# A change to a kernel

A Trainium2 kernel in Tile. Each change is traced through the code before it is run; then its result is given, and at the end why.

## The inputs

From the reference program:

~~~python
D_MODEL = 1024
BATCH = 1
SEQ = 256
DEPTH = 1
GRID_W = 64
CTX_LEN = 256
MIX_WIDTH = D_MODEL // 2
HEAD_DIM = 64
GQA_HEADS = MIX_WIDTH // HEAD_DIM
GQA_KV_HEADS = GQA_HEADS // 4
NA_HEADS = MIX_WIDTH // HEAD_DIM
NA_WIN_ROWS = 8
NA_WIN_COLS = 16
FOURIER_WIDTH = MIX_WIDTH
FOURIER_GROUPS = 4
FOURIER_GROUP_DIM = FOURIER_WIDTH // FOURIER_GROUPS
CONV_WIDTH = MIX_WIDTH
CONV_KERNEL = 31
N_BRANCHES = 4
N_EXPERTS = 16
N_EXPERT_GROUPS = 4
EXPERTS_PER_GROUP = N_EXPERTS // N_EXPERT_GROUPS
TOP_K = 2
EXPERT_FF = D_MODEL // 2
Q_BLOCK = 128
ROPE_THETA = 10000.0
EPS = 1e-6
ATTN_SCALE = HEAD_DIM ** -0.5
GQA_Q_WIDTH = GQA_HEADS * HEAD_DIM
GQA_KV_WIDTH = GQA_KV_HEADS * HEAD_DIM
NA_WIDTH = NA_HEADS * HEAD_DIM
PROJ_SIZES = (GQA_Q_WIDTH, GQA_KV_WIDTH, GQA_KV_WIDTH, NA_WIDTH, NA_WIDTH, NA_WIDTH,
              FOURIER_WIDTH, 2 * CONV_WIDTH, N_BRANCHES * D_MODEL)
PROJ_SPLITS = tuple(int(v) for v in np.cumsum(PROJ_SIZES)[:-1])
def setup_inputs(seed: int = 0) -> dict:
    key = jax.random.key(seed)
    ks = jax.random.split(key, 22)
    D = D_MODEL
    def nrm(k, shape, std):
        return jax.random.normal(k, shape, jnp.float32) * std
    return {
        "x": nrm(ks[0], (BATCH, SEQ, D), 1.0),
        "c": nrm(ks[1], (BATCH, D), 1.0),
        "ctx": nrm(ks[2], (BATCH, CTX_LEN, D), 1.0),
        "c_ctx": nrm(ks[3], (D,), 1.0),
        "w_mod": nrm(ks[4], (DEPTH, D, 6 * D), 0.5 * D ** -0.5),
        "b_mod": nrm(ks[5], (DEPTH, 6 * D), 0.02),
        "norm1_g": 1.0 + nrm(ks[6], (DEPTH, D), 0.02),
        "norm2_g": 1.0 + nrm(ks[7], (DEPTH, D), 0.02),
        "w_in": nrm(ks[8], (DEPTH, D, IN_WIDTH), D ** -0.5),
        "q_norm_g": 1.0 + nrm(ks[9], (DEPTH, HEAD_DIM), 0.02),
        "k_norm_g": 1.0 + nrm(ks[10], (DEPTH, HEAD_DIM), 0.02),
        "na_rpb": nrm(ks[11], (DEPTH, NA_HEADS, 2 * NA_WIN_ROWS - 1, 2 * NA_WIN_COLS - 1), 0.02),
        "conv_w": nrm(ks[12], (DEPTH, CONV_KERNEL, CONV_WIDTH), CONV_KERNEL ** -0.5),
        "conv_b": nrm(ks[13], (DEPTH, CONV_WIDTH), 0.01),
        "conv_norm_g": 1.0 + nrm(ks[14], (DEPTH, CONV_WIDTH), 0.02),
        "w_branch": nrm(ks[15], (DEPTH, N_BRANCHES, MIX_WIDTH, D), MIX_WIDTH ** -0.5),
        "w_out": nrm(ks[16], (DEPTH, D, D), D ** -0.5),
        "w_router": nrm(ks[17], (D, N_EXPERTS), D ** -0.5),
        "router_bias": nrm(ks[18], (N_EXPERTS,), 0.01),
        "w_expert_gu": nrm(ks[19], (DEPTH, N_EXPERTS, D, 2 * EXPERT_FF), D ** -0.5),
        "w_expert_down": nrm(ks[20], (DEPTH, N_EXPERTS, EXPERT_FF, D), EXPERT_FF ** -0.5),
        "final_norm_g": 1.0 + nrm(ks[21], (D,), 0.02),
    }
def setup_inputs(seed=0):
    import zlib
    import numpy as np
    out = dict(_drawn_inputs(seed))
    spreads = {}
    factors = {'norm1_g': 5.516,
     'q_norm_g': 5.938,
     'k_norm_g': 8.0,
     'na_rpb': 64.0,
     'conv_b': 28.343,
     'conv_norm_g': 38.879,
     'final_norm_g': 7.511,
     'norm2_g': 7.797,
     'router_bias': 3.606}
    for name, (base, spread) in spreads.items():
        noise = np.random.default_rng([zlib.crc32(name.encode()), seed]).standard_normal(out[name].shape)
        drawn = base * np.exp(spread * noise) if base else spread * noise
        out[name] = __import__('jax').numpy.asarray(drawn.astype(out[name].dtype))
    for name, factor in factors.items():
        out[name] = (out[name] * factor).astype(out[name].dtype)
    return out
~~~

## The kernel

This version passes the check below. Parts that the changes do not touch are left out, as marked.

~~~python
from contextlib import ExitStack
import numpy as np
import concourse.bass as bass
import concourse.tile as tile
from concourse import mybir
from concourse._compat import with_exitstack
F32 = mybir.dt.float32
F32R = mybir.dt.float32r
I32 = mybir.dt.int32
BF16 = mybir.dt.bfloat16
AF = mybir.ActivationFunctionType
ALU = mybir.AluOpType
AX = mybir.AxisListType
ET = mybir.EngineType
PSUM = bass.MemoryType.PSUM
P = 128
D = 1024
S = 256
NK = D // P
NT = S // P
HD = 64
NH = 8
MIX = 512
IN_W = 7936
NE = 16
FF = 512
CAP = 64
KC = 31
EPS = 1e-6
GRID_W = 64
NEG = -1.0e30
_PK = {}
# ... lines 33 to 40 left out
PKW = _off
@with_exitstack
def mixer_moe(ctx: ExitStack, tc: tile.TileContext, A, out, dbg=None):
    nc = tc.nc
    V, SC, G, PE = nc.vector, nc.scalar, nc.gpsimd, nc.tensor
    def dump(name, ap):
        if dbg is not None and name in dbg:
            nc.gpsimd.dma_start(dbg[name], ap)
    N_W, N_H = 4, 9
    cp = ctx.enter_context(tc.tile_pool(name="cp", bufs=1))
    small = ctx.enter_context(tc.tile_pool(name="small", bufs=4))
    wp = ctx.enter_context(tc.tile_pool(name="wp", bufs=N_W))
    hp = ctx.enter_context(tc.tile_pool(name="hp", bufs=N_H))
    banks = {}
    def set_banks(stack, name, **n):
        banks["pool"] = stack.enter_context(tc.tile_pool(name=name, bufs=1, space=PSUM))
        banks["n"] = n
    def pt(tag, name):
        return banks["pool"].tile([P, 512], F32, tag=tag, bufs=banks["n"][tag], name=name)
    def mm_t(name):
        return pt("mm", name)
    def sc_t(name):
        return pt("sc", name)
    def tr_t(name):
        return pt("tr", name)
    def o_t(name):
        return pt("o", name)
    pk = cp.tile([P, PKW], F32, name="pk")
    nc.scalar.dma_start(pk, A["pk"])
    def pks(n):
        o, w = _PK[n]
        return pk[:, o : o + w]
# ... lines 73 to 75 left out
    xs = cp.tile([P, NT, D], F32, name="xs")
    nc.scalar.dma_start(xs, A["x"].rearrange("(t p) d -> p t d", p=P))
    g1c = cp.tile([P, NK], F32, name="g1c")
    a1 = cp.tile([P, NK, 2], F32, name="a1")
    sh1 = cp.tile([P, NK, 2], F32, name="sh1")
    a2 = cp.tile([P, NK], F32, name="a2")
    sh2 = cp.tile([P, NK], F32, name="sh2")
    crow = cp.tile([P, NE], F32, name="crow")
    G2 = [cp.tile([P, 512], F32, name=f"G2_{i}") for i in range(2)]
    def rstd_of(dst, ssum, n, cols):
        G.tensor_scalar(dst, ssum, 1.0 / n, EPS, op0=ALU.mult, op1=ALU.add)
        G.tensor_tensor(dst, dst, mhalf[:, 0:1].to_broadcast([P, cols]) if cols > 2 else mhalf[:, :cols], op=ALU.pow)
    rp = ctx.enter_context(tc.tile_pool(name="rp", bufs=1))
    ident16 = rp.tile([P, P], BF16, name="ident16")
# ... lines 90 to 92 left out
    hl = phase_a.enter_context(tc.tile_pool(name="hl", bufs=6))
    mp = phase_a.enter_context(tc.tile_pool(name="mp", bufs=1))
    wr2 = mp.tile([P, NK, NE], F32, name="wr2")
    tri16 = mp.tile([P, P], BF16, name="tri16")
    ones16 = mp.tile([P, P], BF16, name="ones16")
    G.tensor_copy(tri16, pks("tri"))
    G.tensor_copy(ones16, ones)
    def big(name, dt=F32):
        return hp.tile([P, 2048], dt, tag="h", name=name)
    def t4(name, shape):
        n = int(np.prod(shape[1:]))
        t = mp.tile([P, 1152], F32, tag="t4", bufs=4, name=name)[:, :n]
        return t if len(shape) == 2 else t.rearrange("p (a b) -> p a b", a=shape[1])
    def t2(name, shape=(P, 512)):
        t = mp.tile([P, 512], F32, tag="t2", bufs=7, name=name)
        if len(shape) == 2:
            return t
        if len(shape) == 3:
            return t.rearrange("p (a b) -> p a b", a=shape[1])
        return t.rearrange("p (a b c) -> p a b c", a=shape[1], b=shape[2])
    cc = pks("cc").rearrange("p (k r) -> p k r", r=2)
    cth = small.tile([P, NK, 2], F32, name="cth", tag="cth", bufs=1)
    SC.activation(cth, cc, AF.Tanh, scale=0.5)
    csil = mp.tile([P, NK, 32], F32, name="csil")
    V.memset(csil, 0.0)
    V.scalar_tensor_tensor(cth, cth, 1.0, cc, op0=ALU.add, op1=ALU.mult)
    V.tensor_scalar_mul(csil[:, :, 0:2], cth, 0.5)
    bm = pks("bm").rearrange("p (s j b) -> p s j b", s=3, j=4)
    def mod_set(s, out):
        acc = pt("md", f"mod{s}")
        for k in range(NK):
            wm = wp.tile([P, 2048], F32, tag="w", name=f"wm{s}_{k}")
            nc.sync.dma_start(wm, A["w_mod"][k * P : (k + 1) * P, 2048 * s : 2048 * (s + 1)])
            for j in range(4):
                PE.matmul(acc[32 * j : 32 * j + 32, :], csil[:, k, :], wm[:, 512 * j : 512 * (j + 1)],
                          start=(k == 0), stop=(k == NK - 1))
            yield
        m = t2(f"m{s}")
        for h in range(2):
            (V.tensor_copy if h else SC.copy)(m[:, 256 * h : 256 * h + 256], acc[:, 256 * h : 256 * h + 256])
        t = tr_t(f"mt_{s}")
        for b in range(4):
            PE.transpose(t[:, 128 * b : 128 * (b + 1)], m[:, 128 * b : 128 * (b + 1)], ident)
        mt = small.tile([P, 4, 4, 2], F32, name=f"mc_{s}", tag="mc", bufs=2)
        V.tensor_tensor(mt.rearrange("p j b r -> p b j r"), t.rearrange("p (b j r) -> p b j r", b=4, j=4)[:, :, :, 0:2],
                        bm[:, s].rearrange("p j b -> p b j").unsqueeze(3).to_broadcast([P, 4, 4, 2]), op=ALU.add)
        out.append(mt)
    def mod_vec(i, dst):
        acc = mp.tile([P, D], F32, name=f"acc{i}", tag="macc", bufs=1)
        for k2 in range(NK // 2):
            wm = wp.tile([P, 2, D], F32, tag="w", name=f"wv{i}_{k2}")
            nc.sync.dma_start(wm, A["w_mod"][2 * P * k2 : 2 * P * (k2 + 1), D * i : D * (i + 1)]
                              .rearrange("(k p) n -> p k n", p=P))
            for k in (2 * k2, 2 * k2 + 1):
                for j in range(2):
                    s = slice(512 * j, 512 * j + 512)
                    if k == 0:
                        V.tensor_scalar_mul(acc[:, s], wm[:, k % 2, s], csil[:, k, 0:1])
                    else:
                        V.scalar_tensor_tensor(acc[:, s], wm[:, k % 2, s], csil[:, k, 0:1], acc[:, s],
                                               op0=ALU.mult, op1=ALU.add)
                yield
        t = pt("md", f"mt_{i}")
        for b in range(NK):
            PE.matmul(t[:, 2 * b : 2 * b + 2], acc[:, P * b : P * (b + 1)], ones[:, 0:2], start=True, stop=True)
        V.tensor_tensor(dst, t[:, : 2 * NK].rearrange("p (b r) -> p b r", r=2)[:, :, 0],
                        pks("bm")[:, NK * i : NK * (i + 1)], op=ALU.add)
    def row_of(t, col, m=P):
        for b in range(4):
            PE.matmul(t[:, P * b : P * (b + 1)], col[:, b : b + 1].to_broadcast([P, m]), ident, start=True, stop=True)
    def turned_norm(src, dst, xT, name):
        ssum = small.tile([P, NT], F32, name=f"ss{name}", tag="ss")
        for t in range(NT):
            SC.activation(xT[:, 1024 * t : 1024 * (t + 1)], src[:, t, :], AF.Square, accum_out=ssum[:, t : t + 1])
        rstd = small.tile([P, NT], F32, name=f"rs{name}", tag="rs")
        rstd_of(rstd, ssum, D, NT)
        for t in range(NT):
            V.tensor_scalar_mul(dst[:, t, :], src[:, t, :], rstd[:, t : t + 1])
        for kk in range(4):
            tp = tr_t(f"xtr{name}{kk}")
            for k2 in range(2):
                for t in range(NT):
                    PE.transpose(tp[:, 256 * k2 + 128 * t : 256 * k2 + 128 * (t + 1)],
                                 dst[:, t, (2 * kk + k2) * P : (2 * kk + k2 + 1) * P], ident)
            (SC.copy if kk % 2 else V.tensor_copy)(xT[:, 512 * kk : 512 * (kk + 1)], tp)
        return xT.rearrange("p (k t) -> p k t", k=NK)
    H = []
    def modulated(xT, r, name):
        hi = big(f"hhi{name}", F32R).rearrange("p (k t) -> p k t", k=NK)
        lo = big(f"hlo{name}", F32R).rearrange("p (k t) -> p k t", k=NK)
        for k in range(NK):
            f = xT[:, k, :]
# ... lines 185 to 202 left out
    def side_work():
        for every, first, steps, g in list(aside):
            if n_prod[0] >= first and n_prod[0] % every == 0:
                for _ in range(steps):
                    if next(g, "end") == "end":
                        aside[:] = [a for a in aside if a[3] is not g]
                        break
    def stream(src, kt, name, sub=V.tensor_tensor):
        raw = wp.tile([P, 2048], F32, tag="w", name=f"w_{name}")
        n = 2048 // kt
        nc.sync.dma_start(raw.rearrange("p (k n) -> p k n", k=kt), src.rearrange("(k p) n -> p k n", p=P))
        ws = []
        for q in range(2):
            s = slice(1024 * q, 1024 * (q + 1))
            w = [hl.tile([P, 1024], F32R, tag="hl", name=f"w{c}_{name}{q}") for c in "hl"]
            SC.copy(w[0], raw[:, s])
            sub(w[1], raw[:, s], w[0].bitcast(F32), op=ALU.subtract)
            ws.append([v.rearrange("p (k n) -> p k n", n=n) for v in w])
        return ws
    def product(src, kt, targets, name, ws=None):
        ws = ws or stream(src, kt, name)
        for dst, f in targets:
            for k in range(kt):
                w = ws[2 * k // kt]
                for wi, xi in ((0, 0), (0, 1), (1, 0)):
                    a, b = f(k, w[wi][:, k % (kt // 2), :], xi)
                    PE.matmul(dst, a, b, start=(k == 0 and wi + xi == 0), stop=(k == kt - 1 and wi == 1))
        n_prod[0] += 1
        side_work()
    def tok_major(X, t):
        return lambda k, w, xi: (X[xi][:, k, 128 * t : 128 * (t + 1)], w)
    def ch_major(X, ct):
        return lambda k, w, xi: (w[:, 128 * ct : 128 * (ct + 1)], X[xi][:, k, :])
    def in_cols(c0, name, kind, rs=(0,), ws=None):
        accs = [mm_t(f"{name}_{r}") for r in rs]
        targets = [(a[:, 256 * i : 256 * (i + 1)], kind(H[r], i)) for a, r in zip(accs, rs) for i in range(2)]
        product(A["w_in"][:, c0 : c0 + 256], NK, targets, name, ws)
        return accs
    def halves(acc):
        return acc.rearrange("p (c q) -> p c q", c=2)
    ws0 = stream(A["w_in"][:, :256], NK, "gq0", G.tensor_tensor)
    modulated(xlT, 0, "l")
# ... lines 245 to 247 left out
    for n in ("q", "k"):
        ccs = mp.tile([P, NT, HD], F32, name=f"rc{n}")
        sss = mp.tile([P, NT, HD], F32, name=f"rs{n}")
        G.tensor_tensor(ccs, ropec, pks(f"{n}g").unsqueeze(1).to_broadcast([P, NT, HD]), op=ALU.mult)
        G.tensor_tensor(sss, ropes, pks(f"{n}gs").unsqueeze(1).to_broadcast([P, NT, HD]), op=ALU.mult)
        rt[n] = (ccs, sss)
    def rest_of_mod():
# ... lines 255 to 258 left out
        V.tensor_tensor(wr2, wr, a2.unsqueeze(2).to_broadcast([P, NK, NE]), op=ALU.mult)
        t = pt("md", "crow")
        for k in range(NK):
            PE.matmul(t[:, :NE], sh2[:, k : k + 1].to_broadcast([P, P]), wr[:, k, :], start=(k == 0), stop=(k == NK - 1))
        V.tensor_copy(crow, t[:, :NE])
        yield
        yield from mod_vec(2, g1c)
        g2c = small.tile([P, NK], F32, name="g2c", tag="g2c", bufs=1)
# ... lines 267 to 273 left out
        yield
    aside.append((1, 2, 1, rest_of_mod()))
    def rope(dst, src, n, t, nh):
        ccs, sss = rt[n]
        b = lambda ap: ap.unsqueeze(1).to_broadcast([P, nh, ap.shape[-1]])
        tmp = mp.tile([P, nh, HD], F32, name=f"ropet_{n}{t}", tag=f"ropet{n}", bufs=1)
        V.tensor_tensor(tmp[:, :, 0::2], src[:, :, 1::2], b(sss[:, t, 0::2]), op=ALU.mult)
        V.tensor_tensor(tmp[:, :, 1::2], src[:, :, 0::2], b(sss[:, t, 1::2]), op=ALU.mult)
        V.tensor_tensor(src, src, b(ccs[:, t, :]), op=ALU.mult)
        V.tensor_tensor(dst, src, tmp, op=ALU.add)
    def head_rstd(dst, src, nh, name):
        sq = t2(f"sq_{name}")[:, : nh * HD].rearrange("p (h d) -> p h d", h=nh)
        SC.activation(sq, src, AF.Square)
        V.tensor_reduce(dst, sq, axis=AX.X, op=ALU.add)
        rstd_of(dst, dst, HD, nh)
    def split(hi, lo, src, scale=None):
        if scale is None:
            SC.copy(hi, src)
            V.tensor_sub(lo, src, hi.bitcast(F32))
        else:
            SC.activation(hi, src, AF.Copy, scale=scale)
            V.scalar_tensor_tensor(lo, src, scale, hi.bitcast(F32), op0=ALU.mult, op1=ALU.subtract)
    qG = big("qG", F32R).rearrange("p (a i q) -> p a i q", a=2, i=4)
    qs = mp.tile([P, NT, NH], F32, name="qs")
    gq = [in_cols(256 * c, f"gq{c}", tok_major, ws=None if c else ws0)[0] for c in range(2)]
    ctxs = big("ctxs").rearrange("p (t d) -> p t d", t=NT)
    nc.sync.dma_start(ctxs, A["ctx"].rearrange("(t p) d -> p t d", p=P))
    modulated(turned_norm(ctxs, ctxs, big("xTc"), "c"), 1, "c")
    for t in range(NT):
        qq = t2(f"qq{t}", (P, NH, HD))
        for c in range(2):
            SC.copy(qq[:, 4 * c : 4 * c + 4, :], gq[c][:, 256 * t : 256 * t + 256].rearrange("p (h d) -> p h d", h=4))
        head_rstd(qs[:, t, :], qq, NH, f"q{t}")
        G.tensor_scalar_mul(qs[:, t, :], qs[:, t, :], HD ** -0.5)
        qr = t2(f"qr{t}", (P, 4, 2, HD))
        for g in range(2):
            rope(qr[:, :, g, :], qq[:, 4 * g : 4 * g + 4, :], "q", t, 4)
        tp = tr_t(f"qtr{t}")
        for i in range(4):
            PE.transpose(tp[:, 128 * i : 128 * (i + 1)], qr[:, i].rearrange("p g d -> p (g d)"), ident)
        s = slice(128 * t, 128 * (t + 1))
        split(qG[:, 0, :, s], qG[:, 1, :, s], tp.rearrange("p (i q) -> p i q", i=4))
    kT = mp.tile([P, 2, 4, P], F32R, name="kT")
    vg = mp.tile([P, 4, P], F32, name="vg")
    gkv = in_cols(512, "gkv", tok_major, (0, 1))
    for r in range(2):
        for t in range(NT):
            kt = 2 * r + t
            acc = gkv[r][:, 256 * t : 256 * t + 256]
            SC.copy(vg[:, kt, :], acc[:, 128:256])
            kk = mp.tile([P, 2, HD], F32, name=f"kk{kt}", tag="kk", bufs=2)
            SC.copy(kk, acc[:, :128].rearrange("p (h d) -> p h d", h=2))
            kr = small.tile([P, 2], F32, name=f"kr{kt}", tag="kr")
            head_rstd(kr, kk, 2, f"k{kt}")
            kn = mp.tile([P, 2, HD], F32, name=f"kn{kt}", tag="kn", bufs=2)
            for h in range(2):
                V.tensor_scalar_mul(kk[:, h, :], kk[:, h, :], kr[:, h : h + 1])
            if r == 0:
                rope(kn, kk, "k", t, 2)
            else:
                V.tensor_tensor(kn, kk, pks("kg").unsqueeze(1).to_broadcast([P, 2, HD]), op=ALU.mult)
            tp = tr_t(f"ktr{kt}")
            PE.transpose(tp[:, :P], kn.rearrange("p h d -> p (h d)"), ident)
            split(kT[:, 0, kt, :], kT[:, 1, kt, :], tp[:, :P])
    CT = 4
    zp = t4("zp", (P, CT, S + KC - 1))
    G.memset(zp[:, :, 0 : KC // 2], 0.0)
    G.memset(zp[:, :, KC // 2 + S :], 0.0)
    tb = t4("tb", (P, CT, S))
    for c in range(2):
        acc, = in_cols(3328 + 256 * c, f"cb{c}", ch_major)
        SC.activation(tb[:, 2 * c : 2 * c + 2, :], halves(acc), AF.Tanh, scale=0.5)
    cv = t4("cv", (P, CT, S))
    convw = pks("convw").rearrange("p (c k) -> p c k", c=CT)
    for c in range(2):
        acc, = in_cols(2816 + 256 * c, f"ca{c}", ch_major)
        V.scalar_tensor_tensor(zp[:, 2 * c : 2 * c + 2, KC // 2 : KC // 2 + S], tb[:, 2 * c : 2 * c + 2, :], 1.0,
                               halves(acc), op0=ALU.add, op1=ALU.mult)
    def conv_taps():
        for ct in range(CT):
            V.tensor_scalar_mul(cv[:, ct, :], zp[:, ct, 0:S], convw[:, ct, 0:1])
            for j in range(1, KC):
                V.scalar_tensor_tensor(cv[:, ct, :], zp[:, ct, j : j + S], convw[:, ct, j : j + 1], cv[:, ct, :],
                                       op0=ALU.mult, op1=ALU.add)
                yield
            V.tensor_scalar(cv[:, ct, :], cv[:, ct, :], 0.5, pks("convb")[:, ct : ct + 1], op0=ALU.mult, op1=ALU.add)
    taps = conv_taps()
    aside.append((1, 0, 4, taps))
    def attention(name, q_of, k_of, v_of, scale_of, bias, y):
        yhi, ylo = y
        for m in range(NH // 2):
            PTs = []
            for hh in range(2):
                h = 2 * m + hh
                prs = [t2(f"p{name}{h}{t}") for t in range(NT)]
                if bias is not None:
                    for t in range(NT):
                        nc.gpsimd.dma_start(prs[t][:, :S], bias[h, P * t : P * (t + 1), :])
                PT = []
                for t in range(NT):
                    s = sc_t(f"s{name}{h}{t}")
                    for i, (a, b) in enumerate(((0, 0), (0, 1), (1, 0))):
                        PE.matmul(s, q_of(h, t, a), k_of(h, b), start=(i == 0), stop=(i == 2))
                    pr = prs[t]
                    if bias is not None:
                        V.tensor_tensor(s[:, :S], s[:, :S], pr[:, :S], op=ALU.add)
                    nm = small.tile([P, 1], F32, name=f"nm{name}{h}{t}", tag="nm")
                    V.tensor_reduce(nm, s, axis=AX.X, op=ALU.max, negate=True)
                    sc = scale_of(h, t)
                    if sc is not None:
                        G.tensor_scalar_mul(nm, nm, sc)
                    sm = small.tile([P, 1], F32, name=f"sm{name}{h}{t}", tag="sm")
                    SC.activation(pr, s, AF.Exp, bias=nm, scale=1.0 if sc is None else sc, accum_out=sm)
                    V.reciprocal(sm, sm)
                    V.tensor_scalar_mul(pr, pr, sm)
                    tp = tr_t(f"pt{name}{h}{t}")
                    for kt in range(4):
                        PE.transpose(tp[:, 128 * kt : 128 * (kt + 1)], pr[:, 128 * kt : 128 * (kt + 1)], ident)
                    pT = t2(f"PT{name}{h}{t}")
                    SC.copy(pT, tp)
                    PT.append(pT)
                PTs.append(PT)
            o = tr_t(f"o{name}{m}")
            for t in range(NT):
                for kt in range(4):
                    for hh in range(2):
                        PE.matmul(o[64 * hh : 64 * hh + 64, 128 * t : 128 * t + 128], v_of(2 * m + hh, kt),
                                  PTs[hh][t][:, 128 * kt : 128 * kt + 128], start=(kt == 0), stop=(kt == 3))
            split(yhi[:, m, :], ylo[:, m, :], o[:, :S])
    def new_y(n):
        y = big(f"y{n}", F32R).rearrange("p (a c t) -> p a c t", a=2, c=4)
        return y[:, 0], y[:, 1]
    kTn = [big(f"kTn{i}", F32R).rearrange("p (m k) -> p m k", m=4) for i in range(2)]
    for c in range(2):
        accs = in_cols(1280 + 256 * c, f"nk{c}", ch_major, (0, 1))
        for r in range(2):
            m, s = slice(2 * c, 2 * c + 2), slice(256 * r, 256 * r + 256)
            split(kTn[0][:, m, s], kTn[1][:, m, s], halves(accs[r]))
    vn = big("vn").rearrange("p (k c) -> p k c", k=4)
    for c in range(2):
        accs = in_cols(1792 + 256 * c, f"nv{c}", tok_major, (0, 1))
        for r in range(2):
            SC.copy(vn[:, 2 * r : 2 * r + 2, 256 * c : 256 * c + 256], halves(accs[r]))
    y0 = new_y(0)
    attention("g",
              lambda h, t, a: qG[64 * (h // 4) : 64 * (h // 4) + 64, a, h % 4, 128 * t : 128 * t + 128],
              lambda h, a: kT[64 * (h // 4) : 64 * (h // 4) + 64, a].rearrange("p k n -> p (k n)"),
              lambda h, kt: vg[:, kt, 64 * (h // 4) : 64 * (h // 4) + 64],
              lambda h, t: qs[:, t, h : h + 1], None, y0)
    dump("y0", y0[0].bitcast(F32))
    qN = big("qN", F32R).rearrange("p (a m q) -> p a m q", a=2, m=4)
    for c in range(2):
        acc, = in_cols(768 + 256 * c, f"nq{c}", ch_major)
        m = slice(2 * c, 2 * c + 2)
        split(qN[:, 0, m, :], qN[:, 1, m, :], halves(acc), HD ** -0.5)
    uf = t4("uf", (P, NT, MIX))
    for c in range(2):
        acc, = in_cols(2304 + 256 * c, f"fu{c}", tok_major)
        SC.copy(uf[:, :, 256 * c : 256 * c + 256], halves(acc))
    y1 = new_y(1)
    attention("n",
              lambda h, t, a: qN[64 * (h % 2) : 64 * (h % 2) + 64, a, h // 2, 128 * t : 128 * t + 128],
              lambda h, a: kTn[a][64 * (h % 2) : 64 * (h % 2) + 64, h // 2, :],
              lambda h, kt: vn[:, kt, 64 * h : 64 * h + 64],
              lambda h, t: None, A["bias"], y1)
    dump("y1", y1[0].bitcast(F32))
    def fourier():
        dft = t4("dft", (P, 1024))
        nc.sync.dma_start(dft, A["dft"][:, :1024])
        dfd = mp.tile([P, 256], F32, name="dfd")
        nc.sync.dma_start(dfd, A["dft"][:, 1024:])
        y = new_y(2)
        for g in range(4):
            acc = mm_t(f"fa{g}")
            for t in range(NT):
                PE.matmul(acc, uf[:, t, 128 * g : 128 * g + 128], dft[:, 512 * t : 512 * t + 512],
                          start=(t == 0), stop=(t == NT - 1))
            fa = t2(f"fa{g}s")
            SC.copy(fa, acc)
            o = tr_t(f"fy{g}")
            PE.matmul(o[:, :S], dfd[:, :128], fa[:, :256], start=True, stop=False)
            PE.matmul(o[:, :S], dfd[:, 128:], fa[:, 256:], start=False, stop=True)
            split(y[0][:, g, :], y[1][:, g, :], o[:, :S])
        dump("y2", y[0].bitcast(F32))
        return y
    def conv_post():
        for _ in taps:
            pass
        y = new_y(3)
        sq = big("csq")
        cvf = cv.rearrange("p c t -> p (c t)")
        SC.activation(sq[:, :1024], cvf, AF.Square)
        ss = tr_t("css")
        for t in range(NT):
            for ct in range(CT):
                PE.matmul(ss[:, 2 * t : 2 * t + 2], sq[:, 256 * ct + 128 * t : 256 * ct + 128 * t + 128],
                          ones[:, 0:2], start=(ct == 0), stop=(ct == CT - 1))
        rs = small.tile([P, NT], F32, name="crs", tag="rs")
        V.tensor_copy(rs, ss[:, 0:4].rearrange("p (t r) -> p t r", r=2)[:, :, 0])
        rstd_of(rs, rs, MIX, NT)
        bc = tr_t("cbc")
        for t in range(NT):
            PE.matmul(bc[:, 128 * t : 128 * t + 128], rs[:, t : t + 1].to_broadcast([P, P]), ident,
                      start=True, stop=True)
        hg = small.tile([P, CT], F32, name="chg", tag="chg", bufs=1)
        G.tensor_scalar_mul(hg, pks("convg"), 0.5)
        V.tensor_tensor(cv, cv, bc[:, :S].unsqueeze(1).to_broadcast([P, CT, S]), op=ALU.mult)
        th = sq[:, 1024:].rearrange("p (c t) -> p c t", c=CT)
        for ct in range(CT):
            SC.activation(th[:, ct, :], cv[:, ct, :], AF.Tanh, scale=hg[:, ct : ct + 1])
            V.scalar_tensor_tensor(cv[:, ct, :], th[:, ct, :], 1.0, cv[:, ct, :], op0=ALU.add, op1=ALU.mult)
            split(y[0][:, ct, :], y[1][:, ct, :], cv[:, ct, :], hg[:, ct : ct + 1])
        dump("y3", y[0].bitcast(F32))
        return y
    units = [(hp, "h")] * (N_H - 2) + [(wp, "w")] * N_W
    n_units = [0]
    W = {}
    def load_units(n):
        for _ in range(n):
            e, q = divmod(n_units[0], 6)
            pool, tag = units[n_units[0] % len(units)]
            n_units[0] += 1
            t = pool.tile([P, 2, 1024], F32, name=f"we{e}_{q}", tag=tag)
            src = A["w_gu"][e, 256 * q : 256 * (q + 1), :] if q < 4 else A["w_down"][e, 256 * (q - 4) : 256 * (q - 3), :]
            nc.sync.dma_start(t, src.rearrange("(k p) n -> p k n", p=P))
            W.setdefault(e, ([], []))[q // 4].extend([t[:, 0, :], t[:, 1, :]])
    merged = big("merged").rearrange("p (k t) -> p k t", k=NK)
    gp = phase_a.enter_context(tc.tile_pool(name="gp", bufs=3))
    for n, get in ((0, lambda: y0), (1, lambda: y1), (2, fourier), (3, conv_post)):
# ... lines 503 to 505 left out
        for half in range(2):
            gts = []
            for c in range(2):
                acc, = in_cols(3840 + 1024 * n + 512 * half + 256 * c, f"gl{n}{half}{c}", ch_major)
                gt = gp.tile([P, 512], F32, name=f"gt{n}{half}{c}", tag="gt")
                SC.activation(gt, acc, AF.Tanh, scale=0.5)
                gts.append(gt)
            zs = [mm_t(f"z{n}{half}{c}") for c in range(2)]
            product(A["w_branch"][n][:, 512 * half : 512 * half + 512], 4,
                    [(zs[dt // 2][:, 256 * (dt % 2) : 256 * (dt % 2) + 256], ch_major(y, dt)) for dt in range(4)],
                    f"br{n}{half}")
            for c in range(2):
                k0 = 4 * half + 2 * c
                mt = merged[:, k0 : k0 + 2, :].rearrange("p k t -> p (k t)")
                if n == 0:
                    V.scalar_tensor_tensor(mt, gts[c], 1.0, zs[c], op0=ALU.add, op1=ALU.mult)
                else:
                    V.scalar_tensor_tensor(gts[c], gts[c], 1.0, zs[c], op0=ALU.add, op1=ALU.mult)
                    G.tensor_tensor(mt, mt, gts[c], op=ALU.add)
# ... lines 525 to 527 left out
    aside.clear()
    mh = big("mh", F32R).rearrange("p (k t) -> p k t", k=NK)
    ml = big("ml", F32R).rearrange("p (k t) -> p k t", k=NK)
    for k in range(NK):
        split(mh[:, k, :], ml[:, k, :], merged[:, k, :], 0.5)
# ... lines 533 to 539 left out
    ssp = small.tile([P, NT, 4], F32, name="ssp", tag="ssp", bufs=1)
    for c in range(4):
        accs = [mm_t(f"wo{c}{t}") for t in range(NT)]
# ... lines 543 to 560 left out
    NG = 4
    N8 = NT * NG
    rstd = rp.tile([P, NT], F32, name="rstd2")
    V.tensor_reduce(rstd, ssp, axis=AX.X, op=ALU.add)
    rstd_of(rstd, rstd, D, NT)
    scr = rp.tile([P, NT, NE], F32, name="scr")
# ... lines 567 to 569 left out
    V.tensor_scalar(scr, scr, 1.0, None, op0=ALU.add)
# ... lines 571 to 573 left out
    sel = rp.tile([P, N8, 4], F32, name="sel")
# ... lines 575 to 577 left out
    def rank4(v, n, name):
        vi = v.unsqueeze(3).to_broadcast([P, n, 4, 4])
        vj = v.unsqueeze(2).to_broadcast([P, n, 4, 4])
        gt = rp.tile([P, n, 4, 4], F32, name=f"gt_{name}")
        eq = rp.tile([P, n, 4, 4], F32, name=f"eq_{name}")
        V.tensor_tensor(gt, vj, vi, op=ALU.is_gt)
        V.tensor_tensor(eq, vj, vi, op=ALU.is_equal)
        gf, ef = (v.rearrange("p n i j -> p (n i j)") for v in (gt, eq))
        V.tensor_tensor(ef, ef, low4[:, : 16 * n], op=ALU.mult)
        V.tensor_tensor(gf, gf, ef, op=ALU.add)
        rk = rp.tile([P, n, 4], F32, name=f"rk_{name}")
        V.tensor_reduce(rk, gt, axis=AX.X, op=ALU.add)
        return rk
    rk = rank4(sel, N8, "e")
    gsc = rp.tile([P, N8, 4], F32, name="gsc")
    V.scalar_tensor_tensor(gsc, rk, 1.5, sel, op0=ALU.is_lt, op1=ALU.mult)
    gsum = rp.tile([P, N8], F32, name="gsum")
    V.tensor_reduce(gsum, gsc, axis=AX.X, op=ALU.add)
    grk = rank4(gsum.rearrange("p (t g) -> p t g", t=NT), NT, "g")
    gsel = rp.tile([P, N8], F32, name="gsel")
    V.tensor_scalar(gsel, grk.rearrange("p t g -> p (t g)"), 0.5, None, op0=ALU.is_lt)
    mask = rp.tile([P, N8, 4], BF16, name="mask")
# ... lines 600 to 609 left out
    key = rp.tile([P, NT, NE], F32, name="key")
    V.tensor_tensor(key, cum[:, : NT * NE].rearrange("p (t e) -> p t e", t=NT), maskv, op=ALU.mult)
    key16 = rp.tile([P, NT, NE], BF16, name="key16")
    G.tensor_copy(key16, key)
    cnt = rp.tile([P, NE], I32, name="cnt")
# ... lines 615 to 622 left out
    gate = rp.tile([P, NT, NE], F32, name="gate")
    V.tensor_tensor(gate, maskv, scr, op=ALU.mult)
    gs = rp.tile([P, NT], F32, name="gs")
    V.tensor_reduce(gs, gate, axis=AX.X, op=ALU.add)
    V.reciprocal(gs, gs)
    V.tensor_tensor(gate, gate, gs.unsqueeze(2).to_broadcast([P, NT, NE]), op=ALU.mult)
# ... lines 629 to 635 left out
    def pinned(ins):
        return ins if free_order else tc.keep_in_program_order(ins)
    def mm(*a, **k):
        pinned(PE.matmul(*a, **k))
    def tr(*a):
        pinned(PE.transpose(*a))
    N_W2 = 5
    w2 = ctx.enter_context(tc.tile_pool(name="w2", bufs=N_W2))
    units += [(w2, "w2")] * N_W2
    ep = ctx.enter_context(tc.tile_pool(name="ep", bufs=2))
    def vt(tag, ov):
        return tag + "v" if ov else tag
    def onehot(e0, ne, blk, name, tag, bufs):
        res = []
        for t in range(NT):
            oh = ep.tile([P, ne, CAP], F32R, name=f"oh{name}{t}", tag=f"{tag}{t}", bufs=bufs)
            io = iota.unsqueeze(1).to_broadcast([P, ne, CAP])
            kb = key[:, t, e0 : e0 + ne].unsqueeze(2).to_broadcast([P, ne, CAP])
            if blk == 0:
                V.tensor_tensor(oh, io, kb, op=ALU.is_equal)
            else:
                V.scalar_tensor_tensor(oh[:, 0, :], iota, float(CAP * blk), kb[:, 0, :], op0=ALU.add, op1=ALU.is_equal)
            res.append(oh)
        return res
    def gather_step(hg, oh, k, name):
        if k % 4 == 0:
            hg.append(ep.tile([P, 4, 4 * CAP], F32, name=f"hg{name}{k}", tag="hg", bufs=3))
# ... lines 663 to 674 left out
    def gather_one(oh, name):
        rows = ep.tile([P, 2, 512], F32, name=f"rw{name}", tag="rwv", bufs=1)
# ... lines 677 to 685 left out
        hg = ep.tile([P, 2 * NK, CAP], F32, name=f"hg{name}", tag="y2v", bufs=1)
        tp = o_t(f"gt{name}")
# ... lines 688 to 695 left out
    def slot_gate(oh, i, e, name, ov=False):
        tp = (o_t if ov else tr_t)(f"gs{name}")
        for p in range(2):
            for t in range(NT):
                mm(tp[64 * p : 64 * p + 64, 0:2], oh[t][:, i, :].bitcast(F32),
                          gate[:, t, e : e + 1].to_broadcast([P, 2]), start=(t == 0), stop=(t == NT - 1))
        gsl = ep.tile([P, 1], F32, name=f"gsl{name}", tag=vt("gsl", ov), bufs=1 if ov else 4)
        V.tensor_copy(gsl, tp[:, 0:1])
        return gsl
    def turned(e0, e1, blk, name, ov=False):
        tp = (o_t if ov else tr_t)(f"ot{name}")
        for t in range(NT):
            for p, e in enumerate((e0, e1)):
                mm(tp[64 * p : 64 * p + 64, 128 * t : 128 * t + 128], key16[:, t, e : e + 1].to_broadcast([P, CAP]),
                          ident16, start=True, stop=True)
        ohT = ep.tile([P, S], F32R, name=f"oT{name}", tag=vt("oT", ov), bufs=1 if ov else 2)
        V.tensor_scalar(ohT, tp[:, :S], pks("slot")[:, blk : blk + 1], None, op0=ALU.is_equal)
        return ohT
    def up(hg_of, gu, name, ov=False, beside=lambda k: None):
        acc = (o_t if ov else mm_t)(f"gu{name}")
        for k in range(NK):
            wv = gu[k].rearrange("p (a j n) -> p a j n", a=2, j=2)
            for j in range(2):
                mm(acc[64 * j : 64 * j + 64, :].rearrange("p (a n) -> p a n", a=2), hg_of(k), wv[:, :, j, :],
                   start=(k == 0), stop=(k == NK - 1))
            beside(k)
        si = ep.tile([P, 256], F32, name=f"si{name}", tag=vt("si", ov), bufs=1)
        SC.activation(si, acc[:, :256], AF.Silu)
        V.tensor_tensor(si, si, acc[:, 256:], op=ALU.mult)
        return si
    def turned_hidden(hid, name, ov=False):
        tp = (o_t if ov else tr_t)(f"ht{name}")
        for c in range(2):
            tr(tp[:, 128 * c : 128 * c + 128], hid[:, 128 * c : 128 * c + 128], ident)
        hT = ep.tile([P, 2, 2, CAP], F32, name=f"hT{name}", tag=vt("hT", ov), bufs=1)
        V.tensor_copy(hT.rearrange("p c j s -> p (c j s)"), tp[:, :256])
        return hT
    def down_raw(hT, dn, flip, name, ov=False):
        y = (o_t if ov else mm_t)(f"y{name}")
        for f in range(4):
            for p in range(2):
                j = p ^ flip
                mm(y[64 * p : 64 * p + 64, :], hT[:, f % 2, f // 2, :], dn[f][:, 512 * j : 512 * j + 512],
                   start=(f == 0), stop=(f == 3))
        return y
    def down(hT, dn, gsl, flip, name):
        y = down_raw(hT, dn, flip, name)
        ys = ep.tile([P, 512], F32, name=f"ys{name}", tag="ys", bufs=1)
        V.scalar_tensor_tensor(ys, y, gsl, G2[flip], op0=ALU.mult, op1=ALU.mult)
        return ys
    def add_to_x(t, j, mms, name):
        o = sc_t(f"sc{name}{t}{j}")
        for i, (a, b) in enumerate(mms):
            mm(o, a, b, start=(i == 0), stop=(i == len(mms) - 1))
        ao = xs[:, t, 512 * j : 512 * j + 512]
        V.tensor_tensor(ao, ao, o, op=ALU.add)
    engs = [ET.PE, ET.DVE, ET.Activation]
    def overflow(e, blk, oh):
# ... lines 754 to 762 left out
        ys = ep.tile([P, 2, 512], F32, name=f"ys{n}", tag="rwv", bufs=1)[:, 0, :]
        y2 = ep.tile([P, 2, 512], F32R, name=f"y2{n}", tag="y2v", bufs=1)
# ... lines 765 to 781 left out
    def finish(i):
        flip = i % 2
        ys = down(hTs.pop(i), W[i][1], gates_.pop(i), flip, f"e{i}")
        if flip == 0:
            pairs[i // 2] = [ep.tile([P, 2, 512], F32R, name=f"y{n}{i}", tag=f"y{n}", bufs=1) for n in "hl"]
        yh, yl = pairs[i // 2]
        for p in range(2):
            r = slice(64 * p, 64 * p + 64)
            split(yh[r, p ^ flip, :], yl[r, p ^ flip, :], ys[r, :])
    def scatter(pair, t, j):
        add_to_x(t, j, [(ohTs[pair][j][:, 128 * t : 128 * t + 128], v[:, j, :]) for v in pairs[pair]], f"e{pair}")
    def turn_hidden(i):
        hTs[i] = turned_hidden(hids.pop(i), f"e{i}")
    def turn_pair(pair, j):
        ohTs.setdefault(pair, []).append(turned(2 * pair + j, 2 * pair + 1 - j, 0, f"e{pair}_{j}"))
    def new_group(e0):
        ohs[e0 // 4] = onehot(e0, 4, 0, f"g{e0}", "oh", 2)
        hgs[e0 // 4] = []
    def gate_of(i):
        gates_[i] = slot_gate(ohs[i // 4], i % 4, i, f"e{i}")
# ... lines 802 to 804 left out
    for i in range(NE):
# ... lines 806 to 810 left out
        if i % 4 == 3 and i + 1 < NE:
            new_group(i + 1)
            for k in range(NK):
                beside[k].append(lambda k=k: gather_step(hgs[g], ohs[g], k, f"g{i + 1}"))
        beside[1].append(lambda: gate_of(i))
        if i >= 1:
            beside[3].append(lambda: turn_hidden(i - 1))
        if i >= 3 and i % 2 == 1:
            for n in range(4):
                beside[(2, 4, 5, 7)[n]].append(lambda n=n: scatter((i - 3) // 2, n // 2, n % 2))
        if i >= 2 and i % 2 == 0:
            for j in range(2):
                beside[2 * j + 4].append(lambda j=j: turn_pair(i // 2 - 1, j))
        q, hg = i % 4, hgs[i // 4]
        hids[i] = up(lambda k: hg[k // 4][:, k % 4, CAP * q : CAP * q + CAP], W[i][0], f"e{i}",
                     beside=lambda k: [f() for f in beside[k]])
        if i >= 1:
            finish(i - 1)
# ... lines 829 to 841 left out
    last = wp.tile([P, 2048], F32, tag="w", name="last")
    fng = last[:, :D]
    nc.scalar.dma_start(fng, A["fng"].unsqueeze(0).to_broadcast([P, D]))
    fs = small.tile([P, NT], F32, name="fs", tag="ss")
    fr = small.tile([P, NT], F32, name="fr", tag="rs")
    fss = small.tile([P, NT, 2], F32, name="fss", tag="fss", bufs=1)
    for t in range(NT):
        SC.activation(last[:, D : D + 512], xs[:, t, :512], AF.Square, accum_out=fss[:, t, 0:1])
        V.scalar_tensor_tensor(last[:, D + 512 :], xs[:, t, 512:], 1.0, xs[:, t, 512:], op0=ALU.mult, op1=ALU.mult,
                               accum_out=fss[:, t, 1:2])
        V.tensor_tensor(fs[:, t : t + 1], fss[:, t, 0:1], fss[:, t, 1:2], op=ALU.add)
    rstd_of(fr, fs, D, NT)
    for t in range(NT):
        for h in range(2):
            s = slice(512 * h, 512 * h + 512)
            V.scalar_tensor_tensor(xs[:, t, s], xs[:, t, s], fr[:, t : t + 1], fng[:, s], op0=ALU.mult, op1=ALU.mult)
            (nc.sync if h else nc.scalar).dma_start(out[128 * t : 128 * t + 128, s], xs[:, t, s])
def _rope_tables():
    t = np.arange(S)
    row = (t // GRID_W).astype(np.float32)
    col = (t % GRID_W).astype(np.float32)
    n = HD // 4
    inv = (np.float32(10000.0) ** (-np.arange(n, dtype=np.float32) / np.float32(n))).astype(np.float32)
    ang = np.concatenate([row[:, None] * inv, col[:, None] * inv], axis=-1).astype(np.float32)
    c, s = np.cos(ang), np.sin(ang)
    cc = np.repeat(c, 2, axis=1)
    ss = np.stack([-s, s], axis=-1).reshape(S, HD)
    return cc.astype(np.float32), ss.astype(np.float32)
def _dft_tables():
    l = np.arange(S)
    a = 2.0 * np.pi * ((l[:, None] * l[None, :]) % S) / S
    d = np.arange(P)
    b = 2.0 * np.pi * ((d[:, None] * d[None, :]) % P) / P
    cl = np.concatenate([np.cos(a), np.sin(a)], axis=1) / np.sqrt(S)
    cl = cl.reshape(NT, P, 2 * S).transpose(1, 0, 2).reshape(P, -1)
    cd = np.concatenate([np.cos(b), -np.sin(b)], axis=1) / np.sqrt(P)
    return np.concatenate([cl, cd], axis=1).astype(np.float32)
def _cols(v):
    return np.asarray(v).reshape(-1, P).T
def layout(i):
    f = {k: np.asarray(v) for k, v in i.items()}
    rows = lambda v: np.broadcast_to(np.asarray(v)[None, :], (P, v.shape[0]))
    swap = lambda v: v.reshape(-1, 2)[:, ::-1].reshape(-1)
    cc, ss = _rope_tables()
    tab = lambda v: v.reshape(NT, P, HD).transpose(1, 0, 2).reshape(P, -1)
    qg, kg = f["q_norm_g"][0], f["k_norm_g"][0]
    parts = dict(
        cc=np.stack([_cols(f["c"][0]), _cols(f["c_ctx"])], axis=2).reshape(P, -1),
        n1g=_cols(f["norm1_g"][0]), n2g=_cols(f["norm2_g"][0]),
        ident=np.eye(P), convw=f["conv_w"][0].T.reshape(4, P, KC).transpose(1, 0, 2).reshape(P, -1),
        convb=_cols(f["conv_b"][0]), convg=_cols(f["conv_norm_g"][0]),
        ones=np.ones((P, P)), tri=np.triu(np.ones((P, P))),
        iota=rows(np.arange(1, CAP + 1)), ropec=tab(cc), ropes=tab(ss),
        qg=rows(qg), qgs=rows(swap(qg)), kg=rows(kg), kgs=rows(swap(kg)),
        wr=f["w_router"].reshape(NK, P, NE).transpose(1, 0, 2).reshape(P, -1), rb=rows(f["router_bias"]),
        low4=rows(np.tile(np.tril(np.ones((4, 4)), -1).reshape(-1), 8)), mhalf=np.full((P, 2), -0.5),
        bm=_cols(f["b_mod"][0]),
        slot=np.arange(P)[:, None] % CAP + 1 + CAP * np.arange(4)[None, :],
# ... lines 900 to 912 left out
    return dict(
        pk=pk, x=f["x"][0], ctx=f["ctx"][0], w_mod=f["w_mod"][0], w_in=f["w_in"][0],
        dft=_dft_tables(), bias=bias, w_branch=f["w_branch"][0], w_out=f["w_out"][0],
        w_gu=f["w_expert_gu"][0], w_down=f["w_expert_down"][0], fng=f["final_norm_g"],
    )
def kernel(**inputs):
    import concourse.bacc as bacc
    from concourse.bass_utils import run_bass_kernel_spmd
    nc = bacc.Bacc("TRN2", target_bir_lowering=False, num_devices=1)
    arrays, aps = {}, {}
    for n, a in layout(inputs).items():
        a = np.ascontiguousarray(a)
        arrays[f"in_{n}_dram"] = a
        aps[n] = nc.dram_tensor(f"in_{n}_dram", a.shape, mybir.dt.from_np(a.dtype), kind="ExternalInput").ap()
    out = nc.dram_tensor("out_0_dram", (S, D), F32, kind="ExternalOutput").ap()
    with tile.TileContext(nc) as tc:
        mixer_moe(tc, aps, out)
    r = run_bass_kernel_spmd(nc, [arrays], core_ids=[0])
    return np.asarray(r.results[0]["out_0_dram"]).reshape(1, S, D)
~~~

## The check

Each version is built for the chip and then run in the instruction-level simulator with its race detector on. The run must end, and the outputs must be finite and agree with the reference within bounds. A version can fail by a data race, a semaphore race, a deadlock, NaN or inf, wrong values, a read of memory that it has not written, or a refusal by the build. The simulator fills memory that was never written with NaN and refuses most reads of bytes that still belong to an earlier tile. Tile gives a tile its slot at its first write; tiles of one tag take their slots in the order in which the code first writes them, while other ready work may be reordered; a deadlock over slots is found when the kernel is built.

## Change 1, to the kernel above

~~~diff
--- before.py
+++ after.py
@@ -18,6 +18,7 @@
 S = 256
 NK = D // P
 NT = S // P
+HS = S // 2 + 1
 HD = 64
 NH = 8
 MIX = 512
@@ -99,12 +100,12 @@
     G.tensor_copy(ones16, ones)
     def big(name, dt=F32):
         return hp.tile([P, 2048], dt, tag="h", name=name)
-    def t4(name, shape):
+    def t4(name, shape, dt=F32):
         n = int(np.prod(shape[1:]))
-        t = mp.tile([P, 1152], F32, tag="t4", bufs=4, name=name)[:, :n]
+        t = mp.tile([P, 1152], dt, tag="t4", bufs=4, name=name)[:, :n]
         return t if len(shape) == 2 else t.rearrange("p (a b) -> p a b", a=shape[1])
-    def t2(name, shape=(P, 512)):
-        t = mp.tile([P, 512], F32, tag="t2", bufs=7, name=name)
+    def t2(name, shape=(P, 512), dt=F32, tag="t2", bufs=7):
+        t = mp.tile([P, 512], dt, tag=tag, bufs=bufs, name=name)
         if len(shape) == 2:
             return t
         if len(shape) == 3:
@@ -293,7 +294,12 @@
         else:
             SC.activation(hi, src, AF.Copy, scale=scale)
             V.scalar_tensor_tensor(lo, src, scale, hi.bitcast(F32), op0=ALU.mult, op1=ALU.subtract)
-    qG = big("qG", F32R).rearrange("p (a i q) -> p a i q", a=2, i=4)
+    def stacked(dst, lower, upper, eng):
+        for h in range(2):
+            own, other = slice(64 * h, 64 * h + 64), slice(64 - 64 * h, 128 - 64 * h)
+            eng[0](dst(h)[own], lower[own])
+            eng[1](dst(h)[other], upper[own])
+    qG = big("qG", F32R).rearrange("p (g i q) -> p g i q", g=2, i=4)
     qs = mp.tile([P, NT, NH], F32, name="qs")
     gq = [in_cols(256 * c, f"gq{c}", tok_major, ws=None if c else ws0)[0] for c in range(2)]
     ctxs = big("ctxs").rearrange("p (t d) -> p t d", t=NT)
@@ -311,9 +317,12 @@
         tp = tr_t(f"qtr{t}")
         for i in range(4):
             PE.transpose(tp[:, 128 * i : 128 * (i + 1)], qr[:, i].rearrange("p g d -> p (g d)"), ident)
-        s = slice(128 * t, 128 * (t + 1))
-        split(qG[:, 0, :, s], qG[:, 1, :, s], tp.rearrange("p (i q) -> p i q", i=4))
-    kT = mp.tile([P, 2, 4, P], F32R, name="kT")
+        qhl = [t2(f"q{v}{t}", (P, 4, P), F32R, "st", 1) for v in "hl"]
+        split(*qhl, tp.rearrange("p (i q) -> p i q", i=4))
+        stacked(lambda g: qG[:, g, :, 128 * t : 128 * (t + 1)], *qhl, (SC.copy, SC.copy))
+    kG = big("kG", F32R)
+    kT = kG[:, :1024].rearrange("p (g k n) -> p g k n", g=2, k=4)
+    kTl = kG[:, 1024:1536].rearrange("p (k n) -> p k n", k=4)
     vg = mp.tile([P, 4, P], F32, name="vg")
     gkv = in_cols(512, "gkv", tok_major, (0, 1))
     for r in range(2):
@@ -334,7 +343,9 @@
                 V.tensor_tensor(kn, kk, pks("kg").unsqueeze(1).to_broadcast([P, 2, HD]), op=ALU.mult)
             tp = tr_t(f"ktr{kt}")
             PE.transpose(tp[:, :P], kn.rearrange("p h d -> p (h d)"), ident)
-            split(kT[:, 0, kt, :], kT[:, 1, kt, :], tp[:, :P])
+            kh = mp.tile([P, P], F32R, name=f"kh{kt}", tag="kh", bufs=2)
+            split(kh, kTl[:, kt, :], tp[:, :P])
+            stacked(lambda g: kT[:, g, kt, :], kh, kh, (SC.copy, SC.copy))
     CT = 4
     zp = t4("zp", (P, CT, S + KC - 1))
     G.memset(zp[:, :, 0 : KC // 2], 0.0)
@@ -372,8 +383,8 @@
                 PT = []
                 for t in range(NT):
                     s = sc_t(f"s{name}{h}{t}")
-                    for i, (a, b) in enumerate(((0, 0), (0, 1), (1, 0))):
-                        PE.matmul(s, q_of(h, t, a), k_of(h, b), start=(i == 0), stop=(i == 2))
+                    for i in range(2):
+                        PE.matmul(s, q_of(h, t, i), k_of(h, i), start=(i == 0), stop=(i == 1))
                     pr = prs[t]
                     if bias is not None:
                         V.tensor_tensor(s[:, :S], s[:, :S], pr[:, :S], op=ALU.add)
@@ -408,52 +419,64 @@
         accs = in_cols(1280 + 256 * c, f"nk{c}", ch_major, (0, 1))
         for r in range(2):
             m, s = slice(2 * c, 2 * c + 2), slice(256 * r, 256 * r + 256)
-            split(kTn[0][:, m, s], kTn[1][:, m, s], halves(accs[r]))
+            khl = [t2(f"nk{v}{c}{r}", (P, 2, S), F32R, "st", 1) for v in "hl"]
+            split(*khl, halves(accs[r]))
+            stacked(lambda h: kTn[h][:, m, s], *khl, (SC.copy, SC.copy))
     vn = big("vn").rearrange("p (k c) -> p k c", k=4)
     for c in range(2):
         accs = in_cols(1792 + 256 * c, f"nv{c}", tok_major, (0, 1))
         for r in range(2):
             SC.copy(vn[:, 2 * r : 2 * r + 2, 256 * c : 256 * c + 256], halves(accs[r]))
+    def half(h, i):
+        return slice(64 * h, 64 * h + 64) if i else slice(0, P)
     y0 = new_y(0)
     attention("g",
-              lambda h, t, a: qG[64 * (h // 4) : 64 * (h // 4) + 64, a, h % 4, 128 * t : 128 * t + 128],
-              lambda h, a: kT[64 * (h // 4) : 64 * (h // 4) + 64, a].rearrange("p k n -> p (k n)"),
+              lambda h, t, i: qG[half(h // 4, i), h // 4, h % 4, 128 * t : 128 * t + 128],
+              lambda h, i: (kTl[half(h // 4, 1)] if i else kT[:, h // 4]).rearrange("p k n -> p (k n)"),
               lambda h, kt: vg[:, kt, 64 * (h // 4) : 64 * (h // 4) + 64],
               lambda h, t: qs[:, t, h : h + 1], None, y0)
     dump("y0", y0[0].bitcast(F32))
-    qN = big("qN", F32R).rearrange("p (a m q) -> p a m q", a=2, m=4)
+    qN = big("qN", F32R).rearrange("p (h m q) -> p h m q", h=2, m=4)
+    qNl = t4("qNl", (P, 4, S), F32R)
     for c in range(2):
         acc, = in_cols(768 + 256 * c, f"nq{c}", ch_major)
         m = slice(2 * c, 2 * c + 2)
-        split(qN[:, 0, m, :], qN[:, 1, m, :], halves(acc), HD ** -0.5)
+        qh = t2(f"nqh{c}", (P, 2, S), F32R, "st", 1)
+        split(qh, qNl[:, m, :], halves(acc), HD ** -0.5)
+        stacked(lambda h: qN[:, h, m, :], qh, qh, (SC.copy, SC.copy))
     uf = t4("uf", (P, NT, MIX))
     for c in range(2):
         acc, = in_cols(2304 + 256 * c, f"fu{c}", tok_major)
         SC.copy(uf[:, :, 256 * c : 256 * c + 256], halves(acc))
     y1 = new_y(1)
     attention("n",
-              lambda h, t, a: qN[64 * (h % 2) : 64 * (h % 2) + 64, a, h // 2, 128 * t : 128 * t + 128],
-              lambda h, a: kTn[a][64 * (h % 2) : 64 * (h % 2) + 64, h // 2, :],
+              lambda h, t, i: (qNl[half(h % 2, 1)] if i else qN[:, h % 2])[:, h // 2, 128 * t : 128 * t + 128],
+              lambda h, i: kTn[h % 2][half(h % 2, i), h // 2, :],
               lambda h, kt: vn[:, kt, 64 * h : 64 * h + 64],
               lambda h, t: None, A["bias"], y1)
     dump("y1", y1[0].bitcast(F32))
     def fourier():
-        dft = t4("dft", (P, 1024))
-        nc.sync.dma_start(dft, A["dft"][:, :1024])
+        dft = t4("dft", (P, 4 * HS))
+        nc.sync.dma_start(dft, A["dft"][:, : 4 * HS])
         dfd = mp.tile([P, 256], F32, name="dfd")
-        nc.sync.dma_start(dfd, A["dft"][:, 1024:])
+        nc.sync.dma_start(dfd, A["dft"][:, 4 * HS :])
         y = new_y(2)
         for g in range(4):
             acc = mm_t(f"fa{g}")
             for t in range(NT):
-                PE.matmul(acc, uf[:, t, 128 * g : 128 * g + 128], dft[:, 512 * t : 512 * t + 512],
+                PE.matmul(acc[:, : 2 * HS], uf[:, t, 128 * g : 128 * g + 128], dft[:, 2 * HS * t : 2 * HS * (t + 1)],
                           start=(t == 0), stop=(t == NT - 1))
             fa = t2(f"fa{g}s")
-            SC.copy(fa, acc)
+            SC.copy(fa[:, : 2 * HS], acc[:, : 2 * HS])
             o = tr_t(f"fy{g}")
-            PE.matmul(o[:, :S], dfd[:, :128], fa[:, :256], start=True, stop=False)
-            PE.matmul(o[:, :S], dfd[:, 128:], fa[:, 256:], start=False, stop=True)
-            split(y[0][:, g, :], y[1][:, g, :], o[:, :S])
+            for i in range(2):
+                PE.matmul(o[:, 256 * i : 256 * i + HS], dfd[:, 128 * i : 128 * i + 128], fa[:, HS * i : HS * (i + 1)],
+                          start=True, stop=True)
+            sn = t2(f"fs{g}")
+            SC.copy(sn[:, :HS], o[:, 256 : 256 + HS])
+            V.tensor_tensor(sn[:, 256 : 256 + HS], o[:, :HS], sn[:, :HS], op=ALU.add)
+            V.tensor_tensor(sn[:, 256 + HS : 512], o[:, HS - 2 : 0 : -1], sn[:, HS - 2 : 0 : -1], op=ALU.subtract)
+            split(y[0][:, g, :], y[1][:, g, :], sn[:, 256:])
         dump("y2", y[0].bitcast(F32))
         return y
     def conv_post():
@@ -872,8 +895,10 @@
     a = 2.0 * np.pi * ((l[:, None] * l[None, :]) % S) / S
     d = np.arange(P)
     b = 2.0 * np.pi * ((d[:, None] * d[None, :]) % P) / P
-    cl = np.concatenate([np.cos(a), np.sin(a)], axis=1) / np.sqrt(S)
-    cl = cl.reshape(NT, P, 2 * S).transpose(1, 0, 2).reshape(P, -1)
+    sn = np.sin(a)[:, :HS]
+    sn[:, HS - 1] = 0.0
+    cl = np.concatenate([np.cos(a)[:, :HS], sn], axis=1) / np.sqrt(S)
+    cl = cl.reshape(NT, P, 2 * HS).transpose(1, 0, 2).reshape(P, -1)
     cd = np.concatenate([np.cos(b), -np.sin(b)], axis=1) / np.sqrt(P)
     return np.concatenate([cl, cd], axis=1).astype(np.float32)
 def _cols(v):
~~~

### Trace

1. The diff, hunk by hunk.
 - `HS = S // 2 + 1` = 129 is a new constant.
 - `t4` gains `dt`. `t2` gains `dt`, `tag` and `bufs`, so a call can leave tag "t2" (7 slots) for another tag of pool `mp`.
 - `stacked(dst, lower, upper, eng)` makes four copies of 64 partitions each.
 - `qG` changes from (a i q) to (g i q). `qhl`, two tiles of tag "st" with bufs 1, receives the split.
 - `kT` leaves `mp` for `kG`, a `hp` tile of tag "h". `kTl` is columns 1024 to 1535 of it, and `kh` is tag "kh" with 2 slots.
 - `attention` runs two score matmuls instead of three.
 - `kTn` is filled through `khl`, two tiles of tag "st".
 - `qN` becomes (h m q). `qNl` is a "t4" tile and `qh` an "st" tile.
 - `fourier` uses 129 frequencies per half and rebuilds the other 127 by reversed reads. `_dft_tables` shrinks to match.

2. Arithmetic of the score split, GQA. For g = 0, i = 0, `half` gives 0:128. `qG` holds q_hi on partitions 0:64 and q_lo on 64:128, while `kT[:, 0]` holds kh on 0:64 and the same kh rows copied to 64:128. The sum is q_hi·k_hi + q_lo·k_hi. For i = 1 the slice is 0:64, giving q_hi·k_lo from `kTl`. For g = 1, own is 64:128 and other is `slice(64 - 64, 128 - 64)` = 0:64, which mirrors it. All three products are present, and both operands of each matmul start on the same partition.

3. The same for NA. `kTn[h]` holds k_hi in its own half and k_lo in the other; `qN[:, h]` holds q_hi in both halves. i = 0 gives q_hi·k_hi + q_hi·k_lo, and i = 1 gives `qNl` own half times `kTn` own half, q_lo·k_hi. Complete.

4. Shapes. `t2(f"q{v}{t}", (P, 4, P), F32R, "st", 1)` views 512 columns as 4 by 128. `qG[:, g, :, 128t:128t+128]` is [P, 4, 128], so `stacked` slices [64, 4, 128] on both sides. `khl` is (P, 2, 256), matching `kTn[h][:, m, s]`. `stacked` copies with ScalarE from SBUF to SBUF, which that engine may both read and write.

5. Slots of "st". Does each pair fit? In the q loop:
 `qhl = [t2(f"q{v}{t}", (P, 4, P), F32R, "st", 1) for v in "hl"]`
 Both names, qh0 and ql0, carry the literal tag "st", and the pool is told bufs = 1. That is one slot of 512 × 4 = 2048 bytes for two tiles. Their use is:
 `split(*qhl, tp.rearrange(...))`, which without scale runs `SC.copy(hi, src)` and then `V.tensor_sub(lo, src, hi.bitcast(F32))`.
 At t = 0, `SC.copy` is the first write of qh0 and takes the only slot. `V.tensor_sub` is the first write of ql0 and needs a slot of "st". The slot is free only when qh0 is released.

6. When is qh0 released? A release depends on all of the tile's accessors. The accessors of qh0 are `SC.copy(hi, src)`, `V.tensor_sub(lo, src, hi...)` as a read, and the two copies `eng[0](dst(h)[own], lower[own])` for h = 0 and 1. The `tensor_sub` is itself an accessor. It cannot be placed until ql0 has a slot, and ql0 has none until qh0's release, which waits for that same `tensor_sub`. This is a cycle of one instruction. Reordering of other ready work cannot break it, since no other work releases qh0.

7. Could the two tiles be something other than a shared slot? The name differs (`q{v}{t}`), but slots go by tag, and tag is given explicitly. Elsewhere in the code a hi and lo pair may have a tag each, as in `tag=f"y{n}"` with bufs 1, or several slots, as in `hl` with bufs 6. Neither holds here: `bufs=bufs` passes 1. The suspicion stands as a certain deadlock at t = 0.

8. The other "st" uses. `khl = [t2(f"nk{v}{c}{r}", ...) for v in "hl"]` with `split(*khl, halves(accs[r]))` repeats the cycle four times. `qh = t2(f"nqh{c}", ..., "st", 1)` is a single tile whose low part goes to `qNl`; for c = 1 it waits for c = 0's `stacked` copies, which need nothing of c = 1, so that use would proceed. `kh` has its own tag and its low part goes to `kTl`, so no cycle there.

9. Slots of "h", 9 in number. Before `y0`: hi and lo for "l" and "c" (4), `qG`, `kG`, two `kTn`, `vn` = 9. `y0` would be a tenth, but the last use of the "c" pair is `in_cols(1792 + ..., (0, 1))`; later calls use r = 0 only, so two slots come back before `y0` is written. `modulated` is partly left out, but its two `big` lines are printed.

10. Slots of "t4", 4 in number. Order of first write: zp, tb, cv, qNl, uf, dft. tb is last read in the "ca" loop, so `uf` gets its slot. `dft` takes the slot of `qNl`, whose last reader is attention "n", before `fourier` writes. It fits.

11. Space in `mp`: `kT` leaves (4096 bytes); "st" adds 2048 and "kh" adds 2 × 512 = 1024. The total shrinks by 1024 bytes, so the pool does not outgrow its former space.

12. Fourier. `dft` is 4 × 129 = 516 columns of a 1152 tile. `acc[:, :258]` holds cosine and sine parts, each wholly written before `SC.copy(fa[:, :258])`. `o` takes [0:129] and [256:385] in two complete start/stop groups; the second `start` clears bits in the bank, but not data, and the Trainium skill's PSUM page states that only bits are cleared. Frequencies 0 to 128 are sum, and 129 to 255 read indices 127 down to 1, which is 127 columns into 385:512. sin at index 128 is set to zero, as it should be. VectorE takes one PSUM and one SBUF input, within the one-PSUM-input rule.

13. Weighing. The mathematics, the "h" and "t4" slots and the Fourier symmetry hold. The "st" pair does not: one slot, two tiles alive together, and the write of the second reads the first. It is met on every schedule, while slots are assigned in the build, before any simulated instruction runs. The forecast is a deadlock over slots at `V.tensor_sub` on ql0.

Verdict before the run: it deadlocks (chance of passing: 3 in 100).

### Result

The version deadlocked.

~~~text
DeadlockException: Deadlock detected!
Tile ql0_445 (needed by I-447, InstTensorTensor from kernel.py::293) is waiting for a slot of tag 'st' of pool 'mp' (bufs=1); all of that tag's slots are held by qh0_444.
Tile ktr0_614 (needed by I-615, InstMatmult from kernel.py::345) is waiting for a slot of tag 'tr' of pool 'psA' (bufs=2); all of that tag's slots are held by qtr0_439, qtr1_472.
Tile kn2_658 (needed by I-661, InstTensorTensor from kernel.py::343) is waiting for a slot of tag 'kn' of pool 'mp' (bufs=2); all of that tag's slots are held by kn0_606, kn1_632.
Tile wh_nv01_1224 (needed by I-1226, InstTensorCopy from kernel.py::219) is waiting for a slot of tag 'hl' of pool 'hl' (bufs=6); all of that tag's slots are held by wh_nk10_1089, wh_nk11_1093, wh_nv00_1220, wl_nk10_1090, wl_nk11_1094, wl_nv00_1221.
Tile nk1_1_1086 (needed by I-1145, InstMatmult from kernel.py::230) is waiting for a slot of tag 'mm' of pool 'psA' (bufs=3); all of that tag's slots are held by nk0_0_952, nk0_1_953, nk1_0_1085.
Tile w_fu0_1977 (needed by I-1978, InstDMACopy from kernel.py::214) is waiting for a slot of tag 'w' of pool 'wp' (bufs=4); all of that tag's slots are held by w_nq0_1830, w_nq1_1904, w_nv0_1218, w_nv1_1348.
If the tiles on a line above must be live at the same time, raise bufs= for their tag or give some of them another tag.
  line 953, in kernel: with tile.TileContext(nc) as tc:
~~~

## Trying a fix

Steps 5, 6 and 8 found this fault: `ql0_445` waits at I-447 for tag 'st' (bufs=1), held by `qh0_444`, which I-447 reads. `khl` repeats it. Two slots of tag "st" would grow `mp` beyond its former size; both pairs can borrow from the seven of "t2".

~~~diff
--- before.py
+++ after.py
@@ -318,5 +318,5 @@
         for i in range(4):
             PE.transpose(tp[:, 128 * i : 128 * (i + 1)], qr[:, i].rearrange("p g d -> p (g d)"), ident)
-        qhl = [t2(f"q{v}{t}", (P, 4, P), F32R, "st", 1) for v in "hl"]
+        qhl = [t2(f"q{v}{t}", (P, 4, P), F32R) for v in "hl"]
         split(*qhl, tp.rearrange("p (i q) -> p i q", i=4))
         stacked(lambda g: qG[:, g, :, 128 * t : 128 * (t + 1)], *qhl, (SC.copy, SC.copy))
@@ -420,5 +420,5 @@
         for r in range(2):
             m, s = slice(2 * c, 2 * c + 2), slice(256 * r, 256 * r + 256)
-            khl = [t2(f"nk{v}{c}{r}", (P, 2, S), F32R, "st", 1) for v in "hl"]
+            khl = [t2(f"nk{v}{c}{r}", (P, 2, S), F32R) for v in "hl"]
             split(*khl, halves(accs[r]))
             stacked(lambda h: kTn[h][:, m, s], *khl, (SC.copy, SC.copy))
~~~

Both halves of a pair can now be live among seven "t2" slots. When `ql0` is first written, `qq0`, `sq_q0` and `qr0` need no later work, so at most five slots are wanted. `nqh` keeps the single "st" slot, so `mp` still ends 1024 bytes smaller than before the change. What remains is a fault the build had not reached: the reversed PSUM reads in `fourier`, or a hidden user of "h" or "t4", where nine and four slots are just filled. Chance of passing: 85 in 100.

The patched version passed the check.

The pass confirms that both pairs fit among the seven slots of "t2" and that nothing behind them fails the check; the patched version was not run on a chip. The patch cures the fault and keeps the whole change. It gives up some freedom to overlap: the pairs now take their turn with `qq`, `sq` and `qr`. The `khl` hunk was not tested alone. `qh` in the `qN` loop is a single tile and needs no mending.

## Why change 1 failed

The rule is one of Tile's, and the advice on raising `bufs=` in the message points to it: tiles of one tag share its `bufs` slots, and tiles live at the same time need a slot each. A slot comes back only after every accessor of its tile. Before the change `split` wrote both halves straight into `qG`, which is one tile, and into the two `kTn` tiles, which take two of the nine slots of tag "h", so its second write never waited for the slot that its first write held.

On a chip. The build stops while the instructions are being ordered, so no program exists and nothing reaches a chip.

The trace in hindsight. Steps 5, 6 and 8 decided it, and step 7 closed the escape by name.

Step 9 counts the live tiles of tag "h". `ctxs` and `xTc` also use that tag but are dead by then, and the last use of the "c" pair is the `nv` call. The tile behind `xlT` is made in lines left out, and its only printed reader is `modulated(xlT, 0, "l")`, so the count rests partly on unseen lines. The pass of the patched version bears it out as far as the check goes.

The figures of steps 10 to 12 recount: "st" takes 2048 bytes, `mp` shrinks by 1024, `dft` has 516 columns, and 127 frequencies are mirrored. The patched version leaves the space of `mp` as step 11 found it, since "t2" already had its seven slots. It also keeps the score split and the Fourier change, and both passed.

To carry over. When a change gives tiles a shared tag, a hi and lo pair for instance, count the tiles that must be alive together against `bufs`: if an earlier tile still has a use that is, or waits for, a later tile's first write, each of the two needs its own slot.
